# A change to a kernel

A Trainium2 kernel in raw Bass. Each change is traced through the code before it is run; then its result is given, and at the end why.

## The inputs

From the reference program:

~~~python
D_MODEL = 1024
BATCH = 1
SEQ = 1024
DEPTH = 1
CHUNK = 64
Q_BLOCK = 128
HEAD_DIM = 64
A_HEADS = 4
A_VDIM = 2 * HEAD_DIM
B_HEADS = 8
B_LEFT_CHUNKS = 8
B_BAND = (B_LEFT_CHUNKS + 1) * CHUNK
B_REL_CLIP = 128
C_HEADS = 8
T5_BUCKETS = 32
T5_MAX_DIST = 2048
N_BRANCH = 3
A_QK_W = A_HEADS * 2 * HEAD_DIM
A_V_W = A_HEADS * A_VDIM
B_W = B_HEADS * HEAD_DIM
C_W = C_HEADS * HEAD_DIM
IN_WIDTH = 2 * A_QK_W + A_V_W + 3 * B_W + 3 * C_W + C_HEADS + N_BRANCH * D_MODEL
D_FF = -(-8 * D_MODEL // (3 * 256)) * 256
RMS_EPS = 1e-6
NEG_INF = -1e30
kernel_name = "hybrid_gated_diff_band_forget_block"
_drawn_inputs = setup_inputs
def setup_inputs(seed: int = 0) -> dict:
    key = jax.random.key(seed)
    ks = jax.random.split(key, 20)
    f32 = jnp.float32
    nrm = lambda k, shape, s: jax.random.normal(k, shape, f32) * s
    return {
        "x": nrm(ks[0], (BATCH, SEQ, D_MODEL), 1.0),
        "norm_mix_g": 1.0 + nrm(ks[1], (DEPTH, D_MODEL), 0.05),
        "w_in": nrm(ks[2], (DEPTH, D_MODEL, IN_WIDTH), D_MODEL ** -0.5),
        "b_forget": jax.random.uniform(ks[3], (DEPTH, C_HEADS), f32, 2.0, 6.0),
        "diff_lambda": nrm(ks[4], (DEPTH, 4, HEAD_DIM), 0.1),
        "diff_subln_g": 1.0 + nrm(ks[5], (DEPTH, A_VDIM), 0.05),
        "t5_table": nrm(ks[6], (T5_BUCKETS, A_HEADS), 0.5),
        "b_rel_table": nrm(ks[7], (DEPTH, B_REL_CLIP + CHUNK, B_HEADS), 0.5),
        "w_br_a": nrm(ks[8], (DEPTH, A_V_W, D_MODEL), A_V_W ** -0.5),
        "w_br_b": nrm(ks[9], (DEPTH, B_W, D_MODEL), B_W ** -0.5),
        "w_br_c": nrm(ks[10], (DEPTH, C_W, D_MODEL), C_W ** -0.5),
        "w_out": nrm(ks[11], (DEPTH, D_MODEL, D_MODEL), D_MODEL ** -0.5),
        "norm_ffn_g": 1.0 + nrm(ks[12], (DEPTH, D_MODEL), 0.05),
        "w_gate_up": nrm(ks[13], (DEPTH, D_MODEL, 2 * D_FF), D_MODEL ** -0.5),
        "w_down": nrm(ks[14], (DEPTH, D_FF, D_MODEL), D_FF ** -0.5),
        "final_norm_g": 1.0 + nrm(ks[15], (D_MODEL,), 0.05),
    }
def setup_inputs(seed=0):
    import zlib
    import numpy as np
    out = dict(_drawn_inputs(seed))
    spreads = {}
    factors = {'diff_lambda': 50.801}
    for name, (base, spread) in spreads.items():
        noise = np.random.default_rng([zlib.crc32(name.encode()), seed]).standard_normal(out[name].shape)
        drawn = base * np.exp(spread * noise) if base else spread * noise
        out[name] = __import__('jax').numpy.asarray(drawn.astype(out[name].dtype))
    for name, factor in factors.items():
        out[name] = (out[name] * factor).astype(out[name].dtype)
    return out
~~~

## The kernel

This version passes the check below. Parts that the changes do not touch are left out, as marked.

~~~python
import math
from contextlib import ExitStack
import numpy as np
import concourse.bass as bass
from concourse import mybir
F32 = mybir.dt.float32
F32R = mybir.dt.float32r
ALU = mybir.AluOpType
ACT = mybir.ActivationFunctionType
AX = mybir.AxisListType
P = 128
D = 1024
T = 1024
KT = D // P
TT = T // P
HALF = 512
# ... lines 17 to 21 left out
BR_K = BR_W // P
# ... lines 23 to 46 left out
KH = KT // 2
PRODUCTS = JOINS = 7
# ... lines 49 to 51 left out
T_PARTS, T_STEPS = 2, 22
# ... lines 53 to 100 left out
def build(nc, x, norm_mix_g, w_in, b_forget, diff_lambda, diff_subln_g, t5_table, b_rel_table,
# ... lines 102 to 119 left out
    with ExitStack() as whole:
        sb = lambda name, shape, dt=F32: whole.enter_context(nc.sbuf_tensor(name, shape, dt))
        keep = dict(
# ... lines 123 to 125 left out
            gain_ffn=sb("gain_ffn", [P, KT]),
# ... lines 127 to 138 left out
        keep |= {n: whole.enter_context(nc.semaphore(n)) for n in (
            "gate_raw", "up_raw", "w_summed", "w_high", "w_low", "product", "first_out", "joined", "t_sums", "t_high", "t_low")}
        ps = whole.enter_context(nc.psum_tensor("ps", [P, 8 * HALF], F32))
# ... lines 142 to 144 left out
        with ExitStack() as late:
            merged = late.enter_context(nc.sbuf_tensor("merged", [P, KT * T], F32))
            keep["act_hi"] = late.enter_context(nc.sbuf_tensor("act_hi", [P, BR_K, T], F32R))
            keep["act_lo"] = late.enter_context(nc.sbuf_tensor("act_lo", [P, BR_K, T], F32R))
            block_merge(nc, ps, keep, scratch, merged, x_tiles, w_in_k, (w_br_a, w_br_b, w_br_c), w_out)
            block_ffn(nc, ps, keep, scratch, merged, x_tiles, w_out, w_gate_up, w_down, final_norm_g, out)
def bank(ps, n, width=HALF, rows=P):
# ... lines 152 to 156 left out
def block_norm(nc, ps, keep, scratch, x_tiles, norm_mix_g, w_in_k, b_forget, diff_lambda, diff_subln_g,
               t5_table, b_rel_table, norm_ffn_g, t5_onehot, rel_onehot):
    h_hi, h_lo = keep["h_hi"], keep["h_lo"]
    with ExitStack() as ctx:
        sb = lambda name, shape, dt=F32: ctx.enter_context(nc.sbuf_tensor(name, shape, dt))
        sem = lambda name: ctx.enter_context(nc.semaphore(name))
# ... lines 163 to 207 left out
        tables[0] = tuple(x[:, :] for x in tables[0])
        def turn_bank(g):
            return bank(ps, 2 + g % 4)
# ... lines 211 to 218 left out
        def _(sp):
# ... lines 220 to 233 left out
            with nc.allow_non_contiguous_dma(reason="a few hundred short runs, once"):
                sp.dma_start(keep["gain_ffn"][:, :], norm_ffn_g[0].rearrange("(k p) -> p k", p=P)).then_inc(late_loaded, 16)
# ... lines 236 to 275 left out
        def _(act):
# ... lines 277 to 288 left out
            def scale(t):
                act.wait_ge(rstd_done, 1 if t < 3 else 3)
                nc.scalar.activation(x_all[:, t, :], x_all[:, t, :], ACT.Copy, scale=rstd[:, t:t + 1]).then_inc(scaled_act, 1)
            def h_high(g):
                half, k = divmod(g, KT)
                act.wait_ge(turned, g + 1)
                nc.scalar.activation(h_hi[:, k, half * HALF:(half + 1) * HALF], turn_bank(g), ACT.Copy,
                                     scale=keep["gain_mix"][:, k:k + 1]).then_inc(h_hi_done, 1)
# ... lines 297 to 314 left out
            scale(2)
# ... lines 316 to 334 left out
            scale(7)
# ... lines 336 to 351 left out
        def _(dve):
# ... lines 353 to 357 left out
            def square(t):
                dve.wait_ge(x_loaded[t], 16)
                nc.vector.tensor_tensor_reduce(out=junk[:, 2 + t % 4 // 2, :], in0=x_all[:, t, :], in1=x_all[:, t, :], scale=1.0, scalar=0.0,
# ... lines 361 to 372 left out
            def h_low(g):
# ... lines 374 to 376 left out
                nc.vector.scalar_tensor_tensor(out=h_lo[part], in0=turn_bank(g), scalar=keep["gain_mix"][:, k:k + 1],
# ... lines 378 to 400 left out
            for j in range(2):
                nc.vector.tensor_tensor_reduce(
                    out=lam_prod[:, j, :], in0=lam_in[:, 2 * j * HD:(2 * j + 1) * HD],
                    in1=lam_in[:, (2 * j + 1) * HD:(2 * j + 2) * HD], scale=1.0, scalar=0.0,
# ... lines 405 to 428 left out
        def _(pe):
# ... lines 430 to 441 left out
            def turn_block(g, j):
                half, k = divmod(g, KT)
                return nc.tensor.transpose(turn_bank(g)[:, j * P:(j + 1) * P],
# ... lines 445 to 520 left out
def block_attention(nc, ps, keep, scratch, w_in_k, w_br_b):
    h_hi, h_lo, ident = keep["h_hi"], keep["h_lo"], keep["ident_r"][:, :].bitcast(F32)
    with ExitStack() as ctx:
        sb = lambda name, shape, dt=F32: ctx.enter_context(nc.sbuf_tensor(name, shape, dt))
        sem = lambda name: ctx.enter_context(nc.semaphore(name))
# ... lines 526 to 567 left out
        turn_bank = [bank(ps, 4), bank(ps, 5)]
# ... lines 569 to 579 left out
        def turned_place(pt, b, i, m, tile, size):
            at = tiles_of(b, i)[0] + tile - keys_of(b, 2 * (i // 2))[0]
            return pt[:, m, at:at + size, (i % 2) * P:(i % 2 + 1) * P]
# ... lines 583 to 683 left out
        def _(act):
# ... lines 685 to 687 left out
            def project_out(unit, g, par):
# ... lines 689 to 697 left out
                else:
                    nc.scalar.activation(q_st[0:HD, par, 0, cols], src[0:HD, :], ACT.Copy, scale=HD ** -0.5).then_inc(proj_hi, 1)
                    nc.scalar.activation(q_st[HD:P, par, 1, cols], src[HD:P, :], ACT.Copy, scale=HD ** -0.5).then_inc(proj_hi, 1)
            def v_hi(b, c, lc, par):
                act.wait_ge(turned, c["banks"] + (lc + 1))
                if b == 0:
                    dst = v_st[:, par, 4 * lc:4 * lc + 4, 0:P]
                    src = turn_bank[lc % 2].rearrange("p (t f) -> p t f", t=4)
                else:
                    dst = v_st[:, par, 4 * lc:4 * lc + 4, :].rearrange("p t (m x f) -> p t m x f", m=2, x=2)[:, :, :, 0, :]
                    src = turn_bank[lc % 2].rearrange("p (t m f) -> p t m f", t=4, m=2)
                nc.scalar.activation(dst, src, ACT.Copy).then_inc(turned_hi, 1)
            def exp(b, c, s):
# ... lines 711 to 716 left out
                nc.scalar.activation(row, row, ACT.Exp, scale=-1.0,
                                     bias=(shift if b == 2 else neg_max)[:, s % 4:s % 4 + 1],
                                     accum_out=rowsum[:, s % 4:s % 4 + 1]).then_inc(probs_ready, 1)
            def scale_probs(b, c, s):
                row = probs_of(b, s)[:, 0:tiles_of(b, place_of(b, s)[0])[1] * P]
                act.wait_ge(rinv_ready, UPB * UNIT_OUTS + STEPS * (c["unit"] - UPB) + (s + 1))
                nc.scalar.activation(row, row, ACT.Copy, scale=rinv[:, s % 4:s % 4 + 1]).then_inc(scaled[0], 1)
            def chunks_hi(b, c, s):
                done, tile = chunks_through(b, s - 1), 0
                i, m = place_of(b, s)
                for j, size in enumerate(chunks_of(b, i)):
                    lc = done + j
                    act.wait_ge(turned, c["banks"] + (V_CHUNKS + lc + 1))
                    if b == 0:
                        if lc >= 4:
                            act.wait_ge(pv_chunk, c["chunks"] + (lc - 3))
                        nc.scalar.activation(pta_hi[:, lc % 4, 0:size * P], turn_bank[lc % 2][:, 0:size * P], ACT.Copy).then_inc(turned_hi, 1)
                    else:
                        nc.scalar.activation(turned_place(ptb_hi, b, i, m, tile, size),
                                             turn_bank[lc % 2][:, 0:size * P].rearrange("p (t q) -> p t q", q=P),
                                             ACT.Copy).then_inc(turned_hi, 1)
                    tile += size
            def o_low_a(c, i):
                act.wait_ge(pv_chunk, c["chunks"] + chunks_through(0, 2 * i + 1))
                act.wait_ge(rinv_ready, c["outs"] + (i + 1))
                nc.scalar.activation(o_low[:, i % 2 * P:(i % 2 + 1) * P], pv_bank[:, P:2 * P], ACT.Copy,
                                     scale=rinv[:, 2 * (i % 4):2 * (i % 4) + 1]).then_inc(o_low_ready, 1)
# ... lines 744 to 803 left out
        def _(dve):
# ... lines 805 to 822 left out
            def v_low(b, c, lc, par):
                dve.wait_ge(turned_hi, c["banks"] + (lc + 1))
                if b == 0:
                    hi, lo = (v_st[:, par, 4 * lc:4 * lc + 4, x * P:(x + 1) * P] for x in range(2))
                    src = turn_bank[lc % 2].rearrange("p (t f) -> p t f", t=4)
                else:
                    both = v_st[:, par, 4 * lc:4 * lc + 4, :].rearrange("p t (m x f) -> p t m x f", m=2, x=2)
                    hi, lo = (both[:, :, :, x, :] for x in range(2))
                    src = turn_bank[lc % 2].rearrange("p (t m f) -> p t m f", t=4, m=2)
                nc.vector.tensor_tensor(lo, src, hi.bitcast(F32), ALU.subtract).then_inc(turned_out, 1)
            def read_scores(b, c, s):
# ... lines 834 to 844 left out
                nc.vector.tensor_tensor_reduce(out=row_view(probs_of(b, s)[:, 0:n * P], n), in0=scores_view(s, n),
                                               in1=row_view(window, n), scale=-1.0,
# ... lines 847 to 853 left out
            def chunks_low(b, c, s):
                done, tile = chunks_through(b, s - 1), 0
                i, m = place_of(b, s)
                for j, size in enumerate(chunks_of(b, i)):
                    lc = done + j
                    dve.wait_ge(turned_hi, c["banks"] + (V_CHUNKS + lc + 1))
                    if b == 0:
                        nc.vector.tensor_tensor(pta_lo[:, lc % 4, 0:size * P], turn_bank[lc % 2][:, 0:size * P],
                                                pta_hi[:, lc % 4, 0:size * P].bitcast(F32), ALU.subtract).then_inc(turned_out, 1)
                    else:
                        nc.vector.tensor_tensor(turned_place(ptb_lo, b, i, m, tile, size),
                                                turn_bank[lc % 2][:, 0:size * P].rearrange("p (t q) -> p t q", q=P),
# ... lines 866 to 954 left out
        def _(pe):
# ... lines 956 to 992 left out
            def turn_v(c):
                pe.wait_ge(proj_out, 6 * c["unit"] + 6)
                for lc in range(V_CHUNKS):
                    for j in range(4):
                        last = nc.tensor.transpose(turn_bank[lc % 2][:, j * P:(j + 1) * P],
                                                   v_fm[:, (4 * lc + j) * P:(4 * lc + j + 1) * P], ident[:, :])
                    last.then_inc(turned, 1)
            def turn_probs(b, c, s):
# ... lines 1001 to 1009 left out
                for j, size in enumerate(chunks_of(b, i)):
                    lc = done + j
                    pe.wait_ge(turned_out, c["banks"] + (V_CHUNKS + lc - 1))
                    for x in range(size):
                        last = nc.tensor.transpose(turn_bank[lc % 2][:, x * P:(x + 1) * P],
# ... lines 1015 to 1088 left out
def block_merge(nc, ps, keep, scratch, merged, x_tiles, w_in_k, w_br, w_out):
    h_hi, h_lo, ident = keep["h_hi"], keep["h_lo"], keep["ident_r"][:, :].bitcast(F32)
    with ExitStack() as ctx:
        sb = lambda name, shape, dt=F32: ctx.enter_context(nc.sbuf_tensor(name, shape, dt))
        sem = lambda name: ctx.enter_context(nc.semaphore(name))
# ... lines 1094 to 1099 left out
        also = lambda name, shape, dt, begins: nc.alloc_sbuf_tensor_at(name, shape, dt, offset=begins)
        t_half = also("gate_t_half", [P, 6, KH, HALF], F32R, 112640)
        t_whole = also("gate_t_sum", [P, 6, KH, HALF], F32, 112640)
        h_lo_sum = also("gate_h_lo_sum", [P, KT, T], F32, 34816)
        h_hi_room = also("gate_h_hi_room", [P, KH, T], F32, 2048)
        extra = also("gate_w_more", [P, 8, HALF], F32R, 161792)
        res = keep["residual"] = also("residual", [P, TT, D], F32, 178176)
        a_in = h_lo_sum[:, 0:KH, :].rearrange("p k t -> p (k t)").rearrange("p (t f) -> p t f", t=TT)
        sq = h_hi_room[:, 0, :].rearrange("p (n f) -> p n f", n=2)
        o_tile = h_hi_room[:, 1, :].rearrange("p (n f) -> p n f", n=2)
        o_hi = [o_first_hi, keep["act_hi"], h_hi[:, KH:KT, :]]
        o_lo = [o_first_lo, keep["act_lo"], h_lo[:, KH:KT, :]]
# ... lines 1112 to 1132 left out
        gate_raw, up_raw, summed, high, low, product, first_out, joined, t_sums, t_high, t_low = (keep[n] for n in (
            "gate_raw", "up_raw", "w_summed", "w_high", "w_low", "product", "first_out", "joined", "t_sums", "t_high", "t_low"))
# ... lines 1135 to 1150 left out
        def raw(f, n):
            a, b = loaded_a[f % 2], loaded_b[f % 2]
            if n in (SUM_1, SUM_2, SUM_3):
                at = (SUM_1, SUM_2, SUM_3).index(n)
                return keep["bias"][:, 0, at // 2, at % 2 * HALF:(at % 2 + 1) * HALF]
            return {A_1: a[:, 0:HALF], A_2: a[:, HALF:D], SUM_4: b[:, 0:HALF], B_2: b[:, HALF:D]}[n]
        first_sum, up_sum, gate_sum, last_sum = (keep["bias"][:, 1, n // 2, n % 2 * HALF:(n % 2 + 1) * HALF] for n in range(4))
        in_slots = lambda w: [flat2(w[:, 0, 0:KH, :]), flat2(w[:, 0, KH:KT, :]), flat2(w[:, 1, KH:KT, :])]
# ... lines 1159 to 1161 left out
        h_block = lambda kb, half: tuple(a[:, KH * kb:KH * (kb + 1), half * HALF:(half + 1) * HALF] for a in (h_hi, h_lo))
        h11, h12, h21, h22 = (h_block(kb, half) for kb in range(2) for half in range(2))
        t1, t2, t3 = ((t_half[:, 2 * n, :, :], t_half[:, 2 * n + 1, :, :]) for n in range(3))
        t1_sum, t2_sum, t3_sum = (t_whole[:, 2 * n + 1, :, :] for n in range(3))
        t4, t4_sum = h12, h_lo_sum[:, 0:KH, HALF:T]
        ACTIVATIONS = (h11, t1, t2, t3, h21, t4, h22)
        T1_AT, T2_AT, T3_AT, T4_AT = (3, 6), (8, 10), (13, 16), (19, T_STEPS)
# ... lines 1169 to 1298 left out
        def _(act):
# ... lines 1300 to 1307 left out
            def row_high(t):
                act.wait_ge(turned, t + 1)
                nc.scalar.activation(o_hi[2][:, :, t * P:(t + 1) * P], turn_view(t), ACT.Copy,
                                     scale=keep["gain_sub"][:, :]).then_inc(o_hi_done, 1)
# ... lines 1312 to 1323 left out
            def t_hi(block, whole, at, parts=range(T_PARTS)):
                for part in parts:
                    k = slice(KH // T_PARTS * part, KH // T_PARTS * (part + 1))
                    act.wait_ge(t_sums, at[part])
                    nc.scalar.activation(block[0][:, k, :], whole[:, k, :], ACT.Copy).then_inc(t_high, 1)
# ... lines 1329 to 1363 left out
            t_hi(t1, t1_sum, T1_AT)
# ... lines 1365 to 1367 left out
            t_hi(t2, t2_sum, T2_AT)
# ... lines 1369 to 1374 left out
            t_hi(t3, t3_sum, T3_AT)
# ... lines 1376 to 1380 left out
            t_hi(t4, t4_sum, T4_AT, [0])
# ... lines 1382 to 1384 left out
            t_hi(t4, t4_sum, T4_AT, [1])
# ... lines 1386 to 1402 left out
            for q in range(TILES):
# ... lines 1404 to 1417 left out
                if SPLIT_FIRST_AT <= q < SPLIT_FIRST_AT + 2:
# ... lines 1419 to 1421 left out
                    nc.scalar.activation(keep["act_hi"][:, 2 + k, :], merged[:, k * T:(k + 1) * T], ACT.Copy).then_inc(m_high, 1)
# ... lines 1423 to 1425 left out
        def _(dve):
# ... lines 1427 to 1444 left out
            def combine(parts, part, base, whole):
                k = slice(KH // T_PARTS * part, KH // T_PARTS * (part + 1))
                dst = whole[:, k, :]
                for n in range(len(parts) - 1):
                    sign, x = parts[n + 1]
                    if n:
                        dve.wait_ge(t_sums, base + n)
                    nc.vector.tensor_tensor(dst, as_f32(parts[0][1][:, k, :]) if n == 0 else dst, as_f32(x[:, k, :]),
                                            ALU.add if sign else ALU.subtract).then_inc(t_sums, 1)
            def t_lo(block, whole, number, part):
                k = slice(KH // T_PARTS * part, KH // T_PARTS * (part + 1))
                dve.wait_ge(t_high, T_PARTS * number + part + 1)
                nc.vector.tensor_tensor(block[1][:, k, :], whole[:, k, :], block[0][:, k, :].bitcast(F32),
                                        ALU.subtract).then_inc(t_low, 1)
            def w_low(f, n):
                dve.wait_ge(high, PRODUCTS * f + n + 1)
                nc.vector.tensor_tensor(c_lo[n], raw(f, n), c_hi[n].bitcast(F32), ALU.subtract).then_inc(low, 1)
# ... lines 1462 to 1472 left out
            sum_t1 = lambda part: combine([(1, h12[0]), (0, h11[0]), (1, h12[1]), (0, h11[1])], part, 3 * part, t1_sum)
            sum_t2 = lambda part: combine([(1, h22[0]), (0, t1_sum), (1, h22[1])], part, T1_AT[1] + 2 * part, t2_sum)
            sum_t3 = lambda part: combine([(1, h22[0]), (0, h12[0]), (1, h22[1]), (0, h12[1])], part, T2_AT[1] + 3 * part, t3_sum)
            sum_t4 = lambda part: combine([(1, h21[0]), (0, t2[0]), (1, h21[1]), (0, t2[1])], part, T3_AT[1] + 3 * part, t4_sum)
# ... lines 1477 to 1481 left out
            sum_t1(0)
            sum_t1(1)
            gate_low(3)
            dve.wait_ge(t_sums, T1_AT[1])
            sum_t2(0)
            sum_t2(1)
            gate_low(4)
            sum_t3(0)
            sum_t3(1)
            gate_low(5)
            for part in range(T_PARTS):
                t_lo(t1, t1_sum, 0, part)
            for part in range(T_PARTS):
                t_lo(t2, t2_sum, 1, part)
            for part in range(T_PARTS):
                t_lo(t3, t3_sum, 2, part)
            dve.wait_ge(gate_ready, ready_count(PLAIN_GATES, 1))
            dve.wait_ge(t_low, 3 * T_PARTS)
            sum_t4(0)
            w_low(0, A_1)
            w_low(0, SUM_1)
            sum_t4(1)
            w_low(0, SUM_2)
            t_lo(t4, t4_sum, 3, 0)
            w_low(0, SUM_3)
            t_lo(t4, t4_sum, 3, 1)
            for n in range(A_2, PRODUCTS):
                w_low(0, n)
            dve.wait_ge(o_lo_done, TT)
            for f in range(GATE_PAIRS):
                prepare = (lambda *which: [w_low(f + 1, n) for n in which]) if f + 1 < GATE_PAIRS else (lambda *which: None)
# ... lines 1513 to 1527 left out
            for q in range(TILES):
# ... lines 1529 to 1535 left out
                for half in range(2):
                    cols = slice(half * HALF, (half + 1) * HALF)
                    dst = merged[:, nt * T + half * HALF:nt * T + (half + 1) * HALF]
# ... lines 1539 to 1567 left out
                if SPLIT_FIRST_AT <= q < SPLIT_FIRST_AT + 4:
                    k, which = divmod(q - SPLIT_FIRST_AT, 2)
                    if which == 0:
                        dve.wait_ge(m_high, k + 1)
                        nc.vector.tensor_tensor(keep["act_lo"][:, 2 + k, :], merged[:, k * T:(k + 1) * T],
# ... lines 1573 to 1578 left out
        def _(pe):
# ... lines 1580 to 1588 left out
            def pair(f):
                for p in range(PRODUCTS):
# ... lines 1591 to 1611 left out
                    if p in (SUM_1, SUM_2, SUM_3):
                        pe.wait_ge(t_low, T_PARTS * p)
                    if p == B_2:
                        pe.wait_ge(t_low, 4 * T_PARTS)
                    wh, wl = (c[p].rearrange("p (k n) -> p k n", k=KH) for c in (c_hi, c_lo))
                    xh, xl = ACTIVATIONS[p]
                    for k in range(KH):
                        last = three_passes(nc, bank(ps, BANK_OF[p]), wh[:, k, :], wl[:, k, :], xh[:, k, :], xl[:, k, :],
                                            k == 0, k == KH - 1)
# ... lines 1621 to 1667 left out
def block_ffn(nc, ps, keep, scratch, merged, x_tiles, w_out, w_gate_up, w_down, final_norm_g, out):
# ... lines 1669 to 1674 left out
    with ExitStack() as ctx:
        sb = lambda name, shape, dt=F32: ctx.enter_context(nc.sbuf_tensor(name, shape, dt))
        sem = lambda name: ctx.enter_context(nc.semaphore(name))
# ... lines 1678 to 1683 left out
        also = lambda name, shape, dt, begins: nc.alloc_sbuf_tensor_at(name, shape, dt, offset=begins)
        h_lo_sum = also("h_lo_sum", [P, KT, T], F32, 34816)
        bias_half = also("bias_half", [P, 4 * HALF], F32R, 67584)
        gate_half = also("gate_first_half", [P, 2 * HALF], F32R, 83968)
        merged_half = also("merged_half", [P, KT * T], F32R, 112640)
        act_lo_sum = also("act_lo_sum", [P, BR_K, T], F32, 161792)
        stage = also("hidden_stage", [P, 2, T], F32, 145408)
        KB = FT // 2
        half_block = lambda name, begins: also(name, [P, KB, HALF], F32, begins)
        a_block = [half_block("down_a_even", 200704), half_block("down_a_odd", 2048)]
        b_block = [half_block("down_b_even", 178176), half_block("down_b_odd", 24576)]
        first_product = also("down_first", [P, 4, HALF], F32, 47104)
        gain = also("last_gain", [P, D], F32, 55296)
        last_junk = also("last_square", [P, 2, D], F32, 59392)
        ring_w = also("down_ring_w", [P, RING, 2, HALF], F32R, 79872)
        ring_a = also("down_ring_a", [P, RING, 2, HALF], F32R, 112640)
        down_rows = also("down_rows", [P, 2, D], F32, 178176)
# ... lines 1701 to 1706 stand in the diff
        normed = merged[:, 0:4 * D].rearrange("p (t d) -> p t d", t=4)
        junk = merged[:, 4 * D:6 * D].rearrange("p (t d) -> p t d", t=2)
        res_loaded = keep["x_loaded"]
        gain_loaded = sem("gain_loaded")
        res_stored, hidden_stored = sem("res_stored"), [sem("hidden_stored0"), sem("hidden_stored1")]
        half_squared, half_gained = sem("half_squared"), sem("half_gained")
        half_scaled, half_begun = sem("half_scaled"), sem("half_mean_begun")
# ... lines 1714 to 1717 left out
        squared, mean_done, root_done, scaled, turned, h2_hi, h2_lo = (sem("res_" + n) for n in
            ("squared", "mean_done", "root_done", "scaled", "turned", "h_hi", "h_lo"))
        chain = sem("res_chain")
        gate_ready, up_ready, silu_done, hid_done = (sem(n) for n in
            ("ffn_gate_ready", "ffn_up_ready", "silu_done", "hid_done"))
        final_done, out_stored = sem("final_done"), sem("out_stored")
        rstd_done = sem("last_rstd")
        block_loaded = [res_loaded[0:2], res_loaded[2:4]]
        back_loaded, rows_loaded = res_loaded[4:6]
        LOADED_FROM = 32
        (total_loaded, weight_sums_stored), WHOLE_FROM = w_loaded, 16 * (OUT_GROUPS + 2)
# ... lines 1729 to 1735 stand in the diff
        gate_raw, up_raw, summed, high, low, product, first_out, joined, t_sums, t_high, t_low = (keep[n] for n in (
            "gate_raw", "up_raw", "w_summed", "w_high", "w_low", "product", "first_out", "joined", "t_sums", "t_high", "t_low"))
        P_11, P_S1, P_S3, P_S2, P_12, P_22, P_S4 = range(PRODUCTS)
        S3_AT, S1_AT, S2_AT, S4_AT = range(4)
        T1_AT_ROW, T3_AT_ROW, T2_AT_ROW, T4_AT_ROW = range(4)
        STEPS_OUT = PRODUCTS * KB
# ... lines 1742 to 1756 left out
        def turn_bank(g):
            return bank(ps, 4 * (g // KT) + g % 4)
        def out_slab(n):
            return (h_hi[:, n - 2, :], h_lo[:, n - 2, :]) if n in (2, 3) else (act_hi[:, n % 4, :], act_lo[:, n % 4, :])
        GATE_A, SUM_1, SUM_2, SUM_3, GATE_B, UP_B, SUM_4 = range(PRODUCTS)
# ... lines 1762 to 1766 left out
        raw = {GATE_A: w_raw[:, 0, 0:HALF], GATE_B: w_raw[:, 0, HALF:D], "up_a": w_raw[:, 1, 0:HALF], UP_B: w_raw[:, 1, HALF:D]}
        raw[SUM_4] = raw["up_a"]
        for n, b in ((SUM_1, 0), (SUM_2, 1), (SUM_3, 2)):
            raw[n] = keep["bias"][:, 0, b // 2, b % 2 * HALF:(b % 2 + 1) * HALF]
        quarter = lambda whole, n: whole[:, n * 2 * D:(n + 1) * 2 * D].rearrange("p (k t) -> p k t", k=KH)
        late_half = lambda a: a[:, 2:4, :].rearrange("p k (h t) -> p (k h) t", h=2)
        h_block = lambda kb, half: tuple(a[:, KH * kb:KH * (kb + 1), half * HALF:(half + 1) * HALF] for a in (h_hi, h_lo))
# ... lines 1774 to 1783 stand in the diff
        tile_number = lambda h: h - 2 + FIRST_TILE
        block = ctx.enter_context(nc.Block())
        @block.sync
        def _(sp):
            def load(kind, i, number, slot):
                sp.wait_ge(w_split, number - 1)
# ... lines 1790 to 1807 left out
            def store_hidden(h):
                sp.wait_ge(hid_done, 2 * h + 2)
# ... lines 1810 to 1824 left out
            def a_source(q, lo, hi):
                at = {P_S1: S1_AT, P_S3: S3_AT, P_S2: S2_AT, P_S4: S4_AT}.get(q)
                if at is not None:
                    return scratch["token_sums"][at, lo:hi].rearrange("k p c -> p k c")
# ... lines 1829 to 1831 left out
            def b_source(q, lo, hi):
                at = {P_S1: T1_AT_ROW, P_S3: T3_AT_ROW, P_S2: T2_AT_ROW, P_22: T4_AT_ROW}.get(q)
                if at is not None:
                    return scratch["weight_sums"][at, lo:hi].rearrange("k p c -> p k c")
# ... lines 1836 to 1853 left out
            sp.dma_start(scratch["residual"], res[:, :, :]).then_inc(res_stored, 16)
            load_tile(2)
            sp.wait_ge(res_stored, 16)
# ... lines 1857 to 1889 left out
            for q in range(P_S3, PRODUCTS):
                for part, (lo, hi) in enumerate(PARTS):
                    sp.wait_ge(s_low, STEP_FROM + 2 * (KB * (q - 2) + hi))
# ... lines 1893 to 1908 left out
        def _(pool):
            for h in TILES:
# ... lines 1911 to 1919 left out
                nc.gpsimd.tensor_tensor(raw[SUM_2], raw[SUM_1], raw[GATE_A], ALU.subtract).then_inc(summed, 1)
                if h > 2:
                    pool.wait_ge(product, PRODUCTS * (f - 1) + (SUM_3 + 1))
                nc.gpsimd.tensor_tensor(raw[SUM_3], raw[GATE_A], raw["up_a"], ALU.subtract).then_inc(summed, 1)
# ... lines 1924 to 1934 left out
        def slot_free(eng, kind):
            if kind in (G1, U1):
                eng.wait_ge(gate_ready if kind == G1 else up_ready, 2)
        @block.scalar
        def _(act):
# ... lines 1940 to 1944 left out
            def silu_part(j, halves=(0, 1)):
                for x, half in enumerate(halves):
                    n = 2 * j + x
                    act.wait_ge(gate_ready, 2 * j + half + 1)
                    if j:
                        act.wait_ge(hid_done, 2)
# ... lines 1951 to 1957 left out
            for n in range(2, 2 * OUT_GROUPS):
# ... lines 1959 to 1962 left out
                nc.scalar.activation(h_hi[:, n, :], merged[:, n * T:(n + 1) * T], ACT.Copy).then_inc(m_hi, 1)
# ... lines 1964 to 1972 left out
                c = slice(norm * TT + 4 * half, norm * TT + 4 * half + 4)
                act.wait_ge(mean_done, 2 * norm + half + 1)
                nc.scalar.activation(root[:, c], mean[:, c], ACT.Sqrt).then_inc(root_done, 1)
            def h_high(half):
                for k in range(KT):
                    g = half * KT + k
# ... lines 1979 to 1984 stand in the diff
            h_high(0)
            take_squares(range(5, 8), 0)
            take_root(1, 0)
            h_high(1)
            def t_hi(block, whole, sums_done, at):
                for part in range(T_PARTS):
                    k = slice(KH // T_PARTS * part, KH // T_PARTS * (part + 1))
                    act.wait_ge(sums_done, at[part])
                    nc.scalar.activation(block[0][:, k, :], whole[:, k, :], ACT.Copy).then_inc(t_high, 1)
            def w_high(h, n):
                f = tile_number(h)
                if h == 2:
                    act.wait_ge(gate_ready, 4)
                    if n in (SUM_2, SUM_3, SUM_4):
                        act.wait_ge(up_ready, 4)
                else:
                    act.wait_ge(product, PRODUCTS * (f - 1) + (n + 1))
                if n in (GATE_A, GATE_B):
# ... lines 2003 to 2008 left out
            def step_high(n):
# ... lines 2010 to 2017 left out
                if n == 6:
                    act.wait_ge(hid_done, 2 * FT)
                if n >= RING:
                    act.wait_ge(stepped, STEPPED_FROM + n - RING + 1)
                act.wait_ge(block_loaded[q % 2][0 if k < CUT else 1], LOADED_FROM + 32 * (q // 2 + 1))
                nc.scalar.activation(ring_a[:, n % RING, 0, :], a_block[q % 2][:, k, :], ACT.Copy).then_inc(s_high, 1)
                nc.scalar.activation(ring_w[:, (n + 2) % RING, 0, :], b_block[q % 2][:, k, :], ACT.Copy).then_inc(s_high, 1)
            def tile(h):
                f, n = tile_number(h), 2 * h
                prepare = (lambda *which: [w_high(h + 1, x) for x in which]) if h + 1 < FT else (lambda *which: None)
                act.wait_ge(product, PRODUCTS * f + (GATE_A + 1))
                act.wait_ge(hid_done, n - 1)
                nc.scalar.activation(first_sum, bank(ps, 0), ACT.Copy).then_inc(first_out, 1)
                prepare(GATE_A, SUM_1)
                prepare(SUM_2, SUM_3)
                if h + 1 == FT:
                    step_high(0)
                    step_high(1)
                act.wait_ge(joined, JOINS * f + GATE0_DONE)
                nc.scalar.activation(first_sum, first_sum, ACT.Silu).then_inc(silu_done, 1)
                prepare(GATE_B, UP_B)
                prepare(SUM_4)
                if h + 1 == FT:
                    step_high(2)
                    step_high(3)
                act.wait_ge(joined, JOINS * f + GATE1_DONE)
                nc.scalar.activation(up_sum, up_sum, ACT.Silu).then_inc(silu_done, 1)
            silu_part(0)
            split_hi(FIRST_SLABS[2])
# ... lines 2047 to 2061 stand in the diff
            def copy_first_product():
                act.wait_ge(stepped, STEPPED_FROM + KB)
                for t in range(4):
                    nc.scalar.activation(first_product[:, t, :], bank(ps, t), ACT.Copy).then_inc(first_copied, 1)
            def square_half(t, half):
                if half == 0:
                    act.wait_ge(evacuated, EVACUATED_FROM + TAKEN[P_12] + t + 1)
# ... lines 2069 to 2099 left out
            for t in (6, 7):
                act.wait_ge(half_gained, t - 1)
                act.wait_ge(rstd_done, 1)
                nc.scalar.activation(total[:, t, :], total[:, t, :], ACT.Copy, scale=rstd[:, TT + t:TT + t + 1]).then_inc(half_scaled, 1)
            act.wait_ge(squared, TT + 4)
            act.wait_ge(half_squared, 4)
            for t in range(4):
# ... lines 2107 to 2114 left out
                nc.scalar.activation(total[:, t, 0:HALF], total[:, t, 0:HALF], ACT.Copy, scale=rstd[:, col]).then_inc(half_scaled, 1)
        @block.vector
        def _(dve):
# ... lines 2118 to 2134 left out
            def hid_part(j, half, ready_count):
                dve.wait_ge(up_ready, ready_count)
                dve.wait_ge(silu_done, 2 * j + half + 1)
                nc.vector.tensor_tensor(stage[:, j, half * HALF:(half + 1) * HALF], bank(ps, 2 + half), silu[:, half, :],
                                        ALU.mult).then_inc(hid_done, 1)
            def stats(half, norm):
                c = slice(norm * TT + 4 * half, norm * TT + 4 * half + 4)
                dve.wait_ge(squared, norm * TT + 4 * half + 4)
                nc.vector.tensor_scalar(mean[:, c], ssq[:, c], 1.0 / D, EPS, ALU.mult, ALU.add).then_inc(mean_done, 1)
                dve.wait_ge(mean_done, 2 * norm + half + 1)
                dve.wait_ge(root_done, 2 * norm + half + 1)
                newton_rstd(nc, link, rstd[:, c], mean[:, c], root[:, c], inv[:, c], tmp[:, c])
            def h_low(half, ks):
# ... lines 2148 to 2154 stand in the diff
                for t in tiles:
                    if half:
                        dve.wait_ge(turned, KT)
                    nc.vector.tensor_scalar(normed[:, t, :], res[:, 4 * half + t, :], rstd[:, 4 * half + t:4 * half + t + 1],
                                            None, ALU.mult).then_inc(scaled, 1)
            dve.sem_inc(w_split, 2)
            dve.sem_inc(m_lo, 2)
# ... lines 2162 to 2165 left out
            def split_merged(n):
                dve.wait_ge(m_hi, n + 1)
                nc.vector.tensor_tensor(h_lo[:, n, :], merged[:, n * T:(n + 1) * T], h_hi[:, n, :].bitcast(F32),
# ... lines 2169 to 2187 left out
            scale(0, range(0, 2))
            add_group(group, [10])
            scale(0, range(2, 4))
# ... lines 2191 to 2196 left out
            scale(1, range(4))
            h_low(1, range(KT))
            def combine(parts, part, base, whole, steps=None):
                k = slice(KH // T_PARTS * part, KH // T_PARTS * (part + 1))
                dst = whole[:, k, :]
                for n in range(len(parts) - 1) if steps is None else steps:
                    sign, x = parts[n + 1]
                    if n:
                        dve.wait_ge(t_sums, base + n)
                    nc.vector.tensor_tensor(dst, as_f32(parts[0][1][:, k, :]) if n == 0 else dst, as_f32(x[:, k, :]),
                                            ALU.add if sign else ALU.subtract).then_inc(t_sums, 1)
            def t_lo(block, whole, number, part):
                k = slice(KH // T_PARTS * part, KH // T_PARTS * (part + 1))
                dve.wait_ge(t_high, T_PARTS * (4 + number) + part + 1)
                nc.vector.tensor_tensor(block[1][:, k, :], whole[:, k, :], block[0][:, k, :].bitcast(F32),
                                        ALU.subtract).then_inc(t_low, 1)
            def w_low(h, n):
                f = tile_number(h)
                if n in (SUM_1, SUM_2):
                    dve.wait_ge(summed, 4 * f + (2 if n == SUM_1 else 4))
                if h == 2 and n == UP_B:
                    dve.wait_ge(up_ready, 4)
                dve.wait_ge(high, PRODUCTS * f + (n + 1))
                nc.vector.tensor_tensor(c_lo[n], raw[n], c_hi[n].bitcast(F32),
                                        ALU.subtract).then_inc(low, 1)
# ... lines 2222 to 2233 left out
            def sum_tokens(k):
                late = stage[:, (KB + k) % 2, :]
                dve.wait_ge(back_loaded, LOADED_FROM + 16 * (k + 1))
                dve.wait_ge(hid_done, 2 * (KB + k + 1))
# ... lines 2238 to 2240 left out
                nc.vector.tensor_tensor(back[:, 1, :], back[:, 1, :], late[:, HALF:T], ALU.add).then_inc(token_summed, 1)
                if k:
                    dve.wait_ge(back_stored, BACK_FROM + 32 * k)
                nc.vector.tensor_tensor(back_sums[:, 0, :], late[:, HALF:T], back[:, 0, :], ALU.subtract).then_inc(token_summed, 1)
                dve.wait_ge(token_summed, first + 3)
                nc.vector.tensor_tensor(back_sums[:, 1, :], late[:, 0:HALF], back_sums[:, 0, :], ALU.subtract).then_inc(token_summed, 1)
# ... lines 2247 to 2256 stand in the diff
            def tile(h):
                f, n, j = tile_number(h), 2 * h, h % 2
                prepare = (lambda *which: [w_low(h + 1, x) for x in which]) if h + 1 < FT else (lambda *which: None)
                def ready(p):
                    dve.wait_ge(product, PRODUCTS * f + (p + 1))
                def add(dst, a, p, done):
                    dve.wait_ge(joined, JOINS * f + done)
                    nc.vector.tensor_tensor(dst, a, bank(ps, BANK_OF[p]), ALU.add).then_inc(joined, 1)
                prepare(GATE_A)
# ... lines 2266 to 2271 left out
                dve.wait_ge(hid_done, n)
# ... lines 2273 to 2290 left out
                nc.vector.tensor_tensor(stage[:, j, 0:HALF], last_sum, first_sum, ALU.mult).then_inc(hid_done, 1)
                prepare(UP_B)
                if h + 1 == FT:
                    step_low(2)
                    step_low(3)
                ready(SUM_4)
                add(up_sum, up_sum, SUM_4, V_DONE)
                prepare(SUM_4)
# ... lines 2299 to 2344 stand in the diff
            sum_tokens(KB - 1)
            def evacuate(q, rows, cols, first_bank_number):
                dve.wait_ge(stepped, STEPPED_FROM + KB * (q + 1))
                for t in range(4):
                    part = total[:, rows + t, cols]
                    nc.vector.tensor_tensor(part, part, bank(ps, first_bank_number + t), ALU.add).then_inc(evacuated, 1)
# ... lines 2351 to 2414 left out
        def _(pe):
# ... lines 2416 to 2425 left out
            def tile(h):
                f = tile_number(h)
                for p in range(PRODUCTS):
                    pe.wait_ge(low, PRODUCTS * f + (p + 1))
                    if h == 2:
                        pe.wait_ge(silu_done, 4)
                        if p in (SUM_1, SUM_3):
                            pe.wait_ge(hid_done, 4)
                        if p == GATE_B:
                            pe.wait_ge(h2_lo, 2 * KT)
                    elif p == GATE_A:
# ... lines 2437 to 2440 left out
                    if h == 2 and p in (SUM_1, SUM_2, SUM_3):
                        pe.wait_ge(t_low, T_PARTS * (4 + p))
                    if h == 2 and p == UP_B:
                        pe.wait_ge(t_low, 8 * T_PARTS)
                    wh, wl = (c[p].rearrange("p (k n) -> p k n", k=KH) for c in (c_hi, c_lo))
                    xh, xl = ACTIVATIONS[p]
                    for k in range(KH):
                        last = three_passes(nc, bank(ps, BANK_OF[p]), wh[:, k, :], wl[:, k, :], xh[:, k, :], xl[:, k, :],
                                            k == 0, k == KH - 1)
                    last.then_inc(product, 1)
            def up(slab, base_bank, ready, halves=(0, 1), ks=range(KT), arrived=None):
# ... lines 2452 to 2455 left out
                for half in halves:
                    cols = slice(half * HALF, (half + 1) * HALF)
                    if j:
                        pe.wait_ge(silu_done if kind == G1 else hid_done, half + 1)
                    for k in ks:
                        if arrived is not None:
                            pe.wait_ge(h2_lo, max(arrived, half * KT + k + 1))
                        last = three_passes(nc, bank(ps, base_bank + half), wh[:, k, :], wl[:, k, :],
                                            h_hi[:, k, cols], h_lo[:, k, cols], k == 0, k == KT - 1)
                    if KT - 1 in ks:
                        last.then_inc(ready, 1)
            def turn(half, ks):
                pe.wait_ge(scaled, 4 * half + 4)
                for k in ks:
# ... lines 2470 to 2475 stand in the diff
            for kp in range(OUT_GROUPS):
                pe.wait_ge(w_split, 2 * kp + 2)
                pe.wait_ge(m_lo, 2 * kp + 2)
                ns = (2 * kp, 2 * kp + 1)
                if kp == 0:
                    pe.sem_inc(down_ready, OUTS_EARLY)
# ... lines 2482 to 2496 left out
            up(FIRST_SLABS[1], 2, up_ready, [0], range(0, 5))
            turn(1, range(0, 4))
            up(FIRST_SLABS[1], 2, up_ready, [0], range(5, KT))
            turn(1, range(4, KT))
            up(FIRST_SLABS[0], 0, gate_ready, [1], arrived=KT + 1)
            up(FIRST_SLABS[1], 2, up_ready, [1])
            up(FIRST_SLABS[2], 0, gate_ready)
            up(FIRST_SLABS[3], 2, up_ready, (1, 0))
# ... lines 2505 to 2522 left out
            for q in range(PRODUCTS):
                banks_free(q)
                tail = RING if q == PRODUCTS - 1 else 0
                for k in range(KB - tail):
                    pe.wait_ge(s_low, STEP_FROM + 2 * (KB * q + k + 1))
# ... lines 2528 to 2530 left out
                for t in range(4 if tail else 0):
                    for k in range(KB - tail, KB):
                        pe.wait_ge(s_low, STEP_FROM + 2 * (KB * q + k + 1))
# ... lines 2534 to 2563 left out
~~~

## The check

Each version is built for the chip and then run in the instruction-level simulator with its race detector on. The run must end, and the outputs must be finite and agree with the reference within bounds. A version can fail by a data race, a semaphore race, a deadlock, NaN or inf, wrong values, a read of memory that it has not written, or a refusal by the build. The simulator fills memory that was never written with NaN and refuses most reads of bytes that still belong to an earlier tile.

## Change 1, to the kernel above

~~~diff
--- before.py
+++ after.py
@@ -1701,6 +1701,9 @@
         weight_sums = also("weight_sums", [P, 4, HALF], F32, 186368)
         back = also("hidden_back", [P, 2, HALF], F32, 161792)
         back_sums = also("hidden_back_sums", [P, 2, HALF], F32, 165888)
+        h12_raw = also("h12_raw", [P, KH, HALF], F32, 210944)
+        h22_raw = also("h22_raw", [P, KH, HALF], F32, 219136)
+        t4_room = also("t4_room", [P, KH, HALF], F32, 194560)
         total = also("residual_total", [P, TT, D], F32, 145408)
         mean, root, inv, tmp, rstd = (sb("res_" + n, [P, 2 * TT]) for n in ("mean", "root", "inv", "tmp", "rstd"))
         ssq, half_mean = sb("res_ssq", [P, 2 * TT + 4]), sb("res_half_mean", [P, 4])
@@ -1729,7 +1732,7 @@
         back_stored, BACK_FROM = res_stored, 16
         stepped, STEPPED_FROM = down_ready, OUTS * OUT_GROUPS
         evacuated, EVACUATED_FROM = added, OUTS * OUT_GROUPS
-        s_high, s_low, STEP_FROM = h2_hi, h2_lo, 2 * KT
+        s_high, s_low, HIGH_FROM, STEP_FROM = h2_hi, h2_lo, 3 * KT, 2 * KT
         token_summed, weight_summed, SUMS_FROM = m_hi, m_lo, 2 * OUT_GROUPS
         first_copied, COPIED_FROM = w_hi_done, 2 * OUT_GROUPS + 4
         last_bank, BANK_FROM = gate_ready, 4
@@ -1774,10 +1777,10 @@
         h11, h12, h21, h22 = (h_block(kb, half) for kb in range(2) for half in range(2))
         t1, t2 = ((quarter(merged_half, n), quarter(merged_half, n + 1)) for n in (0, 2))
         t3, t4 = (late_half(act_hi), late_half(act_lo)), h12
-        t1_sum, t2_sum, t3_sum, t4_sum = quarter(merged, 1), quarter(merged, 3), late_half(act_lo_sum), h_lo_sum[:, 0:KH, HALF:T]
+        t1_sum, t2_sum, t3_sum, t4_sum = quarter(merged, 1), quarter(merged, 3), late_half(act_lo_sum), t4_room
         ACTIVATIONS = (h11, t1, t2, t3, h21, t4, h22)
         U_DONE, X_DONE, V_DONE, UP1_DONE, GATE0_DONE, UP0_DONE, GATE1_DONE = range(JOINS + 1, 2 * JOINS + 1)
-        T1_AT, T2_AT, T3_AT, T4_AT = (tuple(T_STEPS + n for n in at) for at in ((3, 6), (8, 10), (13, 16), (19, 22)))
+        T1_AT, T2_AT, T3_AT, T4_AT = (tuple(T_STEPS + n for n in at) for at in ((2, 4), (5, 6), (7, 8), (10, 12)))
         FIRST_TILE = GATE_PAIRS
         LAST_TILE = FIRST_TILE + 2 * (PAIRS - 1) - 1
         TILES = range(2, FT)
@@ -1979,6 +1982,11 @@
                     act.wait_ge(turned, g + 1)
                     nc.scalar.activation(h_hi[:, k, half * HALF:(half + 1) * HALF], turn_bank(g), ACT.Copy,
                                          scale=keep["gain_ffn"][:, k:k + 1]).then_inc(h2_hi, 1)
+                    if half and k % KH == KH - 1:
+                        for x in range(KH):
+                            back_k = k - KH + 1 + x
+                            nc.scalar.activation((h22_raw if k >= KH else h12_raw)[:, x, :], turn_bank(half * KT + back_k), ACT.Copy,
+                                                 scale=keep["gain_ffn"][:, back_k:back_k + 1]).then_inc(h2_hi, 1)
             take_squares(range(0, 4), 0)
             take_root(0, 0)
             take_squares([4], 0)
@@ -2047,15 +2055,16 @@
             t_hi(t1, t1_sum, t_sums, T1_AT)
             split_hi(FIRST_SLABS[3])
             t_hi(t2, t2_sum, t_sums, T2_AT)
+            t_hi(t3, t3_sum, t_sums, T3_AT)
             silu_part(1)
-            t_hi(t3, t3_sum, t_sums, T3_AT)
             w_high(2, GATE_A)
             w_high(2, SUM_1)
+            act.wait_ge(up_ready, 3)
+            t_hi(t4, t4_sum, t_sums, T4_AT)
             w_high(2, SUM_2)
             w_high(2, SUM_3)
             w_high(2, GATE_B)
             w_high(2, UP_B)
-            t_hi(t4, t4_sum, t_sums, T4_AT)
             w_high(2, SUM_4)
             for h in TILES:
                 tile(h)
@@ -2148,7 +2157,7 @@
                 for k in ks:
                     g = half * KT + k
                     part = (slice(None), k, slice(half * HALF, (half + 1) * HALF))
-                    dve.wait_ge(h2_hi, g + 1)
+                    dve.wait_ge(h2_hi, g + 1 + (KH if half and k >= KH else 0))
                     nc.vector.scalar_tensor_tensor(out=h_lo[part], in0=turn_bank(g), scalar=keep["gain_ffn"][:, k:k + 1],
                                                    in1=h_hi[part].bitcast(F32), op0=ALU.mult, op1=ALU.subtract).then_inc(h2_lo, 1)
             def scale(half, tiles):
@@ -2247,10 +2256,10 @@
             def step_low(n):
                 q = n // KB
                 k = n - KB * q
-                dve.wait_ge(s_high, STEP_FROM + 2 * n + 1)
+                dve.wait_ge(s_high, HIGH_FROM + 2 * n + 1)
                 nc.vector.tensor_tensor(ring_a[:, n % RING, 1, :], a_block[q % 2][:, k, :], ring_a[:, n % RING, 0, :].bitcast(F32),
                                         ALU.subtract).then_inc(s_low, 1)
-                dve.wait_ge(s_high, STEP_FROM + 2 * n + 2)
+                dve.wait_ge(s_high, HIGH_FROM + 2 * n + 2)
                 slot = (n + 2) % RING
                 nc.vector.tensor_tensor(ring_w[:, slot, 1, :], b_block[q % 2][:, k, :], ring_w[:, slot, 0, :].bitcast(F32),
                                         ALU.subtract).then_inc(s_low, 1)
@@ -2299,46 +2308,46 @@
                 dve.wait_ge(silu_done, n + 2)
                 nc.vector.tensor_tensor(stage[:, j, HALF:T], up_sum, gate_sum, ALU.mult).then_inc(hid_done, 1)
             dve.wait_ge(turned, 2 * KT)
-            dve.wait_ge(h2_hi, 2 * KT)
+            dve.wait_ge(h2_hi, 3 * KT)
             dve.wait_ge(h2_lo, 2 * KT)
-            sum_t1 = lambda part: combine([(1, h12[0]), (0, h11[0]), (1, h12[1]), (0, h11[1])], part, T_STEPS + 3 * part, t1_sum)
-            sum_t2 = lambda part: combine([(1, h22[0]), (0, t1_sum), (1, h22[1])], part, T1_AT[1] + 2 * part, t2_sum)
-            sum_t3 = lambda part: combine([(1, h22[0]), (0, h12[0]), (1, h22[1]), (0, h12[1])], part, T2_AT[1] + 3 * part, t3_sum)
+            sum_t1 = lambda part: combine([(1, h12_raw), (0, h11[0]), (0, h11[1])], part, T_STEPS + 2 * part, t1_sum)
+            sum_t2 = lambda part: combine([(1, h22_raw), (0, t1_sum)], part, T1_AT[1] + part, t2_sum)
+            sum_t3 = lambda part: combine([(1, h22_raw), (0, h12_raw)], part, T2_AT[1] + part, t3_sum)
+            sum_t4 = lambda part: combine([(1, h21[0]), (0, t2_sum), (1, h21[1])], part, T3_AT[1] + 2 * part, t4_sum)
             sum_t1(0)
             sum_t1(1)
             split_lo(FIRST_SLABS[2])
             dve.wait_ge(t_sums, T1_AT[1])
             sum_t2(0)
+            sum_t2(1)
+            sum_t3(0)
+            sum_t3(1)
             hid_part(0, 0, 1)
             hid_part(0, 1, 2)
             split_lo(FIRST_SLABS[3])
-            sum_t2(1)
-            sum_t3(0)
-            sum_t3(1)
+            dve.wait_ge(t_sums, T2_AT[1])
+            dve.wait_ge(res_stored, 16)
+            sum_t4(0)
+            sum_t4(1)
             for part in range(T_PARTS):
                 t_lo(t1, t1_sum, 0, part)
+            dve.wait_ge(t_sums, T4_AT[1])
             for part in range(T_PARTS):
                 t_lo(t2, t2_sum, 1, part)
-            w_low(2, GATE_A)
-            dve.wait_ge(t_sums, T3_AT[1])
             for part in range(T_PARTS):
                 t_lo(t3, t3_sum, 2, part)
-            sum_t4 = lambda part: combine([(1, h21[0]), (0, t2[0]), (1, h21[1]), (0, t2[1])], part, T3_AT[1] + 3 * part, t4_sum)
+            w_low(2, GATE_A)
             w_low(2, SUM_1)
             hid_part(1, 1, 3)
-            dve.wait_ge(up_ready, 3)
-            dve.wait_ge(t_low, 7 * T_PARTS)
-            sum_t4(0)
+            t_lo(t4, t4_sum, 3, 0)
+            t_lo(t4, t4_sum, 3, 1)
             hid_part(1, 0, 4)
             dve.wait_ge(silu_done, 4)
             dve.sem_inc(joined, JOINS)
             w_low(2, SUM_2)
             w_low(2, SUM_3)
-            sum_t4(1)
             w_low(2, GATE_B)
             w_low(2, UP_B)
-            t_lo(t4, t4_sum, 3, 0)
-            t_lo(t4, t4_sum, 3, 1)
             w_low(2, SUM_4)
             for h in TILES:
                 tile(h)
@@ -2470,6 +2479,8 @@
                     g = half * KT + k
                     if k >= 4:
                         pe.wait_ge(h2_lo, g - 3)
+                    if half and k >= KH:
+                        pe.wait_ge(h2_hi, KT + k + 1)
                     for j in range(4):
                         last = nc.tensor.transpose(turn_bank(g)[:, j * P:(j + 1) * P], normed[:, j, k * P:(k + 1) * P], ident[:, :])
                     last.then_inc(turned, 1)
~~~

### Trace

1. Hunks in order.
   - New SBUF names, [P,4,512] F32, 8192 bytes each: `h12_raw` 210944–219136, `h22_raw` 219136–227328, `t4_room` 194560–202752.
   - `s_high` gets its own base `HIGH_FROM = 3 * KT` = 24.
   - `t4_sum` moves to `t4_room`, and the `T*_AT` thresholds shrink.
   - `h_high` adds eight raw copies from PSUM banks 4–7, each raising `h2_hi`.
   - ACT moves `t_hi(t3)` before `silu_part(1)`, and moves `t_hi(t4)` up behind `up_ready` 3.
   - `h_low` and `step_low` use new counts.
   - DVE uses shorter `combine` lists in a new order, with a `res_stored` wait.
   - PE `turn` gains an `h2_hi` wait.

2. `h2_hi` counts, KT = 8, KH = 4. Half 0 gives 1–8. Half 1, k=0..3 gives 9–12, then raw x=0..3 gives 13–16. k=4..7 gives 17–20, then raw gives 21–24. `h_low` for k=0 waits g+1 = 9. For k=4 it waits 12+1+4 = 17, and for k=7 it waits 20. The DVE wait of 3*KT = 24 covers both raw buffers before the sums read them. For half 1, k=3, back_k runs 0..3 into `h12_raw`; at k=7 it runs 4..7 into `h22_raw`. These match `h_block(0,1)` and `h_block(1,1)`.

3. Can PE overwrite a bank before its raw copy has read it? `turn_bank(g)` for g=8..15 is bank 4+g%4. PE k=4 writes bank 4 and waits `KT + k + 1` = 13, which is raw x=0 of bank 4. k=7 waits 16, raw x=3 of bank 7. The older `h2_lo` wait `g - 3` still covers the DVE reader. After g=15, the `up` calls shown write only banks 0–3. `tile(2)` waits on `low`, which DVE raises only after its 24 wait. No overwrite is possible.

4. Could that new wait close a cycle? ACT issues raw x=0..3 before it waits for `turned` 13, and PE k=4 needs only 13 from `h2_hi`. `h2_lo` 9..12 comes from DVE lows needing 9..12. No cycle.

5. Do ACT and DVE read one bank together? Raw x=0 reads bank 4 after high k=3. DVE's low for g=8 reads bank 4 after `h2_hi` 9. Nothing orders those two reads. On silicon the Trainium skill's PSUM page counts reads against reads on one bank and quadrant as a collision. As a memory race, two reads conflict on no data. In time, DVE's low of k=0 starts three ACT copies earlier, so overlap in the same bank is unlikely but possible. `copy_first_product` and `evacuate` for q=0 would wait on the same `stepped` value and could read the same banks, though the `evacuate` calls are left out. This stays a modest risk of a reported bank conflict.

6. Sums. `T_STEPS` = 22. `sum_t1` has three operands, so two steps per part: 23, 24, then 25, 26; `T1_AT` is (24, 26). With base 22+2*part, n=1 waits 23 and 25. `sum_t2` has one step per part: 27, 28, against (27, 28). `sum_t3` gives 29, 30, against (29, 30). `sum_t4` gives 32 and 34, its base 30+2*part waits 31 and 33, and `T4_AT` is (32, 34). All agree.

7. Values. t1 = h12 − h11hi − h11lo, t2 = h22 − t1, t3 = h22 − h12, t4 = h21hi − t2 + h21lo. These are the old combinations, with the raw copy replacing hi plus lo and t2_sum replacing t2's halves. `sum_t2` reads `t1_sum` after `T1_AT[1]`. `sum_t4` reads `t2_sum` after `T2_AT[1]`, before `t_lo(t2)` rewrites quarter 3 in place; the wait for `T4_AT[1]` orders that. `t_lo(t1)` rewrites quarter 1 after `sum_t2` finished, through the `T2_AT[1]` wait.

8. Is `t4_room` free? It covers `res` tiles 4 and 5 ((194560−178176)/4096 = 4). `scale(1, ...)` read them on DVE, ACT squares read them before the mean, and the DMA store reads them too. The DVE wait of `turned` 16 follows the scale, and `dve.wait_ge(res_stored, 16)` covers the store at its full count. `weight_sums` ends at 186368+8192 = 194560, exactly below. `a_block[0]` starts at 200704 and overlaps the last 2048 bytes and both raw buffers. It receives hidden blocks, whose stores wait `hid_done` 2h+2. `t_lo(t4, ..., 1)` precedes `hid_part(1, 0, 4)` on DVE. `b_block[0]` shares 194560–200704, but its first load lines are left out.

9. Can the `res_stored` wait hang? SP issues the store before `load_tile(2)`. Earlier SP lines are partly left out; slab loads wait on `w_split`, and `split_lo(FIRST_SLABS[3])` is before the new wait. Hidden 1 needs DVE past this wait, but no printed line puts its store before the residual store.

10. t4 over h12. `h12` is read by PE half 1. FIRST_SLABS[3] runs halves (1, 0), so `up_ready` 3 means its half 1 is done, and earlier slabs finished before, since matmuls complete in order. ACT waits 3 before `t_hi(t4)`. DVE's `t_lo(t4)` follows `hid_part(1, 1, 3)`, which also waits 3. The removed DVE `up_ready` wait is thereby replaced.

11. ACT/DVE order. `t_hi(t3)` needs `t_sums` 30, which DVE gives without needing `silu_part(1)`. `silu_part(1)` needs `hid_done` 2, from `hid_part(0, ...)` just after `sum_t3`; these wait for `silu_part(0)` and for `up_ready` 1 and 2. `w_high(2, GATE_A)` needs `gate_ready` 4, from FIRST_SLABS[2], split already. `sum_t4` itself has no wait for ACT. `t_low` order stays t1, t2, t3, t4, so PE's 10, 12, 14 and 16 hold.

12. `step_low` waits 24+2n+1 and +2, matching increments after 24. `s_low` keeps 16, since `h2_lo` gets no new increments.

13. Space. The top of the new buffers is 227328 of 229376 bytes. The passing `down_a_even` already reaches 200704+22528 = 223232. The small `sb` tensors (`mean`, `ssq` and others) have no printed address; if any sat in 223232–227328, it would collide with `h22_raw`. The total cannot be formed.

14. Ranking. No certain fault appears. The remaining risks are the paired PSUM reads of step 5, unseen placement near 227328, and unseen SP lines. The riskiest new access is DVE writing `t4_room` over `res`, closed by `dve.wait_ge(res_stored, 16)`. The forecast is that it passes.

Verdict before the run: it passes the check (chance of passing: 73 in 100).

### Result

The version failed with a data race.

~~~text
PsumBankConflict: PSUM bank conflict (core 0): Activation READ(ps) and the earlier DVE READ(ps) both use PSUM bank 4, partitions 0-31, and nothing orders them: the earlier instruction is DVE instruction #1679 and engine Activation is only synchronized with DVE instructions through #1678.
Prior Instruction I-14171 : DVE TensorScalarPtr wait:S[res_h_hi]>=9 out=[dt.float32r@h_lo_set+512:[[8192, 128], [1, 512]]] in=[dt.float32@ps_set+2048:[[4096, 128], [1, 512]], dt.float32@gain_ffn_set:[[8, 128], [1, 1]], dt.float32@h_hi_set+512:[[8192, 128], [1, 512]]] op0=AluOpType.mult reverse0=False op1=AluOpType.subtract reverse1=False apply_transpose=False is_tensor_scalar_addr=False is_scalar_tensor_tensor=True is_tensor_tensor_scan=False negate_second_output=False  update:S[res_h_lo]++1
Current Instruction I-12964 : ACT Activation out=[dt.float32@h12_raw_12289_set:[[2048, 128], [1, 512]]] in=[dt.float32@ps_set+2048:[[4096, 128], [1, 512]], 0, dt.float32@gain_ffn_set:[[8, 128], [1, 1]], 0] func=ActivationFunctionType.Copy  update:S[res_h_hi]++1
~~~

## Trying a fix

Step 5 found this. The message's Activation is raw copy x=0 of bank 4 into `h12_raw`; DVE #1679 is the `h_low` read for g=8, waiting `res_h_hi` 9. All eight raw copies need the matching `h2_lo` count, 9 to 16, before reading.

~~~diff
--- before.py
+++ after.py
@@ -1986,4 +1986,5 @@
                         for x in range(KH):
                             back_k = k - KH + 1 + x
+                            act.wait_ge(h2_lo, half * KT + back_k + 1)
                             nc.scalar.activation((h22_raw if k >= KH else h12_raw)[:, x, :], turn_bank(half * KT + back_k), ACT.Copy,
                                                  scale=keep["gain_ffn"][:, back_k:back_k + 1]).then_inc(h2_hi, 1)
~~~

The waits put each raw copy behind the DVE read of its bank; the next DVE read there already waits `h2_hi` 17 to 20, past raw counts 13 to 16. No cycle appears: lows 9 to 12 need highs 9 to 12, and lows 13 to 16 need counts 17 to 20, all issued before the waiting copies. Remaining risks are unseen tensors near 227328 and left-out SP loads that might touch `t4_room`. Chance of passing: 76 in 100.

The patched version failed with a data race.

~~~text
RaceCondition: Single-core race (core 0)
WRITE(bias) without proper synchronization with prior op READ(bias) which is DVE instruction #1714, but this WRITE is only synchronized with DVE instructions through #1711.
Prior Instruction I-14253 : DVE TensorTensor wait:S[silu_done]>=3 out=[dt.float32@hidden_stage_12275_set+1024:[[2048, 128], [1, 512]]] in=[dt.float32@ps_set+1024:[[4096, 128], [1, 512]], dt.float32@bias_set+2048:[[4096, 128], [1, 512]]] op=AluOpType.mult  update:S[hid_done]++1
Current Instruction I-13047 : ACT Activation wait:S[hid_done]>=3 out=[dt.float32@bias_set+2048:[[4096, 128], [1, 512]]] in=[dt.float32@ps_set:[[4096, 128], [1, 512]], 0, 1, 0] func=ActivationFunctionType.Copy  update:S[first_out]++1
~~~

### A second try, on top of the first

The run shows the first fault gone and another that it hid. In `tile(2)`, n = 4, so ACT waits `hid_done` 3 and writes `first_sum`, at `bias` offset 2048. DVE #1714 is `hid_part(1, 0, 4)`, reading the same half as `silu[:, 0, :]`. `hid_part(0, ...)` gives counts 1 and 2, `hid_part(1, 1, 3)` gives 3 (#1711), the two `t_lo(t4, ...)` are #1712 and #1713, and #1714 gives 4. Before the change, ACT's last `t_hi(t4, ...)` waited for `sum_t4(1)`, issued after `hid_part(1, 0, 4)`; the change moved both ahead of it. ACT must wait for count 4 when h is 2. Later tiles raise n - 1 with the product that reads `first_sum`, so they keep their wait.

~~~diff
--- before.py
+++ after.py
@@ -2036,5 +2036,5 @@
                 prepare = (lambda *which: [w_high(h + 1, x) for x in which]) if h + 1 < FT else (lambda *which: None)
                 act.wait_ge(product, PRODUCTS * f + (GATE_A + 1))
-                act.wait_ge(hid_done, n - 1)
+                act.wait_ge(hid_done, n if h == 2 else n - 1)
                 nc.scalar.activation(first_sum, bank(ps, 0), ACT.Copy).then_inc(first_out, 1)
                 prepare(GATE_A, SUM_1)
~~~

Count 4 comes after the reader named in the message, so the write to `first_sum` follows it. `hid_part(1, 0, 4)` needs only `up_ready` 4 and `silu_done` 3, both reached without `first_out`, so no cycle arises. Every ACT instruction before this write has already run clean. Remaining risks are later: loads into `a_block` and `b_block` over the new buffers, and left-out waits on the `h2_hi` count under another name. Chance of passing: 80 in 100.

The patched version passed the check.

The pass confirms both waits together; no run had the second alone, and the patched version was not run on a chip. The patch cures both faults and adds no spare order. The second forecast says `hid_part(1, 0, 4)` "needs only `up_ready` 4 and `silu_done` 3"; in DVE order it also follows waits for `silu_done` 4 and `t_high`, which `first_out` does not feed either.

## Why change 1 failed

Two engines that access one PSUM bank and quadrant must be ordered, read against read included. The rule comes from the message, and the Trainium skill's PSUM page agrees. In the passing kernel ACT's next read of bank 4 was g=12, behind `turned` 13, and PE's transpose for it waits `h2_lo` 9, which the DVE read raises.

Results on a chip could be harmed: overlapping reads raise an error and mostly return wrong data. Whether they would overlap here was not run; three ACT copies lie between the count that releases DVE's read and the added copy.

The second fault has its own rule: a buffer is free to write only after its last reader, and a wait moved to an earlier point no longer covers a reader that now comes later. The old place of `sum_t4(1)`, behind `hid_part(1, 0, 4)` on DVE, supplied that order, because ACT's last `t_hi(t4, ...)` waited for it. On a chip, an early copy could replace a value that the hidden product still needs.

The trace in hindsight. Step 5 found the exact pair: "DVE's low for g=8 reads bank 4 after `h2_hi` 9. Nothing orders those two reads." It then discounted the finding with "As a memory race, two reads conflict on no data" and with a timing estimate.

The first ignores that the check counts a PSUM bank conflict, and that the page just cited includes reads against reads. The second treats a likely gap as an order, though the test is whether a semaphore orders the pair. The added loop contains no `act.wait_ge`, while `h_low` waits on ACT alone, so step 14's "No certain fault appears" is false.

A second fault stood behind it. Steps 10 and 11 checked `t_hi(t4)` and `sum_t4` in their new places but did not ask which order ACT had drawn from the old place of `sum_t4(1)` after `hid_part(1, 0, 4)`. The printed `act.wait_ge(hid_done, n - 1)` gives 3 at h = 2, one short of the four hidden parts.

The `copy_first_product` and `evacuate` doubt in step 5 concerns lines the change does not touch. The printed lines do not settle it, and the patched version passes with them as they were.

To carry over. When a change adds a read or a write of a PSUM bank, look for a semaphore that orders it against every access of another engine to the same bank and quadrant. Here the first read's handshake ran one way only, and a time gap is no order. When a change moves a wait, or the work that the wait counts, to an earlier place, list the accesses that it used to cover and find what covers each one now.
